# A change to a kernel

A Trainium2 kernel in raw Bass. Each change is traced through the code before it is run; then its result is given, and at the end why.

## The inputs

From the reference program:

~~~python
D_MODEL = 1024
BATCH = 1
SEQ = 256
DEPTH = 1
RMS_EPS = 1e-6
N_BRANCHES = 3
MIX_WIDTH = D_MODEL
ATT_HEAD_DIM = 64
ATT_HEADS = MIX_WIDTH // ATT_HEAD_DIM
BLOCK_Q = 128
SSD_HEAD_DIM = 64
SSD_HEADS = MIX_WIDTH // SSD_HEAD_DIM
SSD_GROUPS = 4
SSD_HEADS_PER_GROUP = SSD_HEADS // SSD_GROUPS
SSD_STATE = 128
SSD_CONV = 4
SSD_CHUNK = 128
SSD_CONV_DIM = MIX_WIDTH + 2 * SSD_GROUPS * SSD_STATE
ML_HEADS = 4
ML_HEAD_DIM = MIX_WIDTH // ML_HEADS
ML_CONV = 4
ML_CHUNK = 128
N_EXPERT_GROUPS = 8
EXPERTS_PER_GROUP = 8
N_EXPERTS = N_EXPERT_GROUPS * EXPERTS_PER_GROUP
TOP_K = 2
D_EXPERT = D_MODEL // 2
MOE_BLOCK = 128
SPLIT_SIZES = (
    MIX_WIDTH, MIX_WIDTH, MIX_WIDTH, ATT_HEADS,
    MIX_WIDTH, SSD_CONV_DIM, SSD_HEADS,
    MIX_WIDTH, MIX_WIDTH, MIX_WIDTH, ML_HEADS, ML_HEADS, MIX_WIDTH,
    N_BRANCHES * D_MODEL,
)
SPLIT_POINTS = tuple(int(v) for v in np.cumsum(SPLIT_SIZES)[:-1])
IN_WIDTH = int(sum(SPLIT_SIZES))
~~~

The reference program's inputs, by name, type and shape:

~~~text
x: float32 [1, 256, 1024]
norm1_w: float32 [1, 1024]
w_in: float32 [1, 1024, 13352]
att_f_bias: float32 [1, 16]
ssd_conv_w: float32 [1, 4, 2048]
ssd_conv_b: float32 [1, 2048]
ssd_dt_bias: float32 [1, 16]
ssd_a_log: float32 [1, 16]
ssd_d: float32 [1, 16]
ssd_norm_w: float32 [1, 1024]
ml_conv_w: float32 [1, 4, 2048]
ml_conv_b: float32 [1, 2048]
ml_i_bias: float32 [1, 4]
ml_f_bias: float32 [1, 4]
ml_norm_w: float32 [1, 1024]
gate_bias: float32 [1, 3072]
w_branch: float32 [1, 3, 1024, 1024]
w_out: float32 [1, 1024, 1024]
norm2_w: float32 [1, 1024]
w_group: float32 [1, 1024, 8]
b_group: float32 [1, 8]
w_expert_router: float32 [1, 1024, 64]
b_expert_router: float32 [1, 64]
w_gate: float32 [1, 64, 1024, 512]
w_up: float32 [1, 64, 1024, 512]
w_down: float32 [1, 64, 512, 1024]
final_norm_w: float32 [1024]
~~~

## The kernel

This version passes the check below. Parts that the changes do not touch are left out, as marked.

~~~python
from contextlib import ExitStack
import concourse.bass as bass
from concourse import mybir
F32 = mybir.dt.float32
I32 = mybir.dt.int32
U32 = mybir.dt.uint32
ALU = mybir.AluOpType
ACT = mybir.ActivationFunctionType
AX_X = mybir.AxisListType.X
P = 128
EPS = 1e-6
MASKED = -1e30
def plan(D, W):
    blocks, units = [], []
    col = 0
    at = {}
    for name, width in (("aq", D), ("ak", D), ("av", D), ("af", 16), ("z", D), ("xbc", 2 * D), ("dt", 16),
                        ("mq", D), ("mk", D), ("mv", D), ("mi", 4), ("mf", 4), ("mo", D), ("g", 3 * D)):
        at[name] = col
        col += width
    assert col == W
    for name in ("aq", "ak", "av", "xbc", "z", "mq", "mk", "mv", "mo", "g", "br", "out"):
        width = {"xbc": 2 * D, "g": 3 * D, "br": 3 * D}.get(name, D)
        for b in range(width // 512):
            if name == "br":
                blocks.append(("br", b // 2, 512 * (b % 2)))
            elif name == "out":
                blocks.append(("out", 0, 512 * b))
            else:
                blocks.append(("in", 0, at[name] + 512 * b))
            n = len(blocks) - 1
            if name in ("av", "mv", "out"):
                units += [(name, n, t, b) for t in range(2)]
            else:
                units += [(name, n, c, 4 * b + c) for c in range(4)]
    return blocks, units, at
def stages(units):
    first = {}
    for u, unit in enumerate(units):
        first.setdefault(unit[0], u)
    follow = [[] for _ in units]
    u0 = first["xbc"]
    for s in range(18):
        follow[u0 + s] += [(k, s - lag) for lag, k in enumerate(("fox_a", "fox_b", "fox_c")) if 0 <= s - lag < 16]
    u0 = first["mq"]
    for s in range(24):
        if s < 8:
            follow[u0 + s] += [("ssd_x", s)] + ([("ssd_cb", s // 2)] if s % 2 else [])
        if s >= 2:
            h = s - 2
            if h < 16:
                follow[u0 + s] += [("ssd_a", h)]
            if 2 <= h < 18:
                follow[u0 + s] += [("ssd_c", h - 2)]
    follow[first["g"]] += [("ssd_norm", 0)]
    for h in range(4):
        u = first["g"] + 2 + 5 * h
        follow[u] += [("ml_a", h)]
        follow[u + 2] += [("ml_b", h)]
        follow[u + 3] += [("ml_c", h)]
    follow[first["g"] + 22] += [("ml_norm", 0)]
    return follow, first
def build_trunk(nc, x, norm1_w, w_in, att_f_bias, ssd_conv_w, ssd_conv_b, ssd_dt_bias, ssd_a_log, ssd_d,
# ... lines 64 to 66 left out
    D = x.shape[2]
    T = x.shape[1]
    NT = T // P
    KC = D // P
    NE = w_gate.shape[1]
    NG = w_group.shape[2]
    EG = NE // NG
    FE = w_gate.shape[3]
    HC = FE // P
    NR = NG + NE
    SLOT = 32
    assert (D, T, NE, NG, FE) == (1024, 256, 64, 8, 512)
    BLOCKS, UNITS, COL = plan(D, w_in.shape[2])
    FOLLOW, FIRST = stages(UNITS)
    NB = len(BLOCKS)
    RING = 3
    BANKS = 3
    NU = len(UNITS)
    LAST = {unit[1]: u for u, unit in enumerate(UNITS)}
    CONSTS = 23
    PAR_IN = 16 * 20
    SMALL_GL = 4
    ML_NEG, ML_W = 4, 4
    RV_RSTD, RV_H2T, RV_GSUB, RV_VD, RV_OHM, RV_POS, RV_ITC, RV_ITEMS = 2, (3, 5), 12, 22, 26, 35, 50, 60
    RA_H2, RA_LGT = (3, 4), 5
    FIN_SQ, FIN_OUT = (5, 10), (12, 14)
    ctx = ExitStack()
    with ctx:
        def sb(name, shape, dt=F32):
            return ctx.enter_context(nc.sbuf_tensor(name, shape, dt))
        def sem(name):
            return ctx.enter_context(nc.semaphore(name))
        xs = sb("xs", [P, NT, D])
# ... lines 100 to 104 left out
        cbm = sb("cbm", [P, 4, 384])
        ident = sb("ident", [P, P])
        tri = sb("tri", [P, P])
        stri = sb("stri", [P, P])
        ones = sb("ones", [P, P])
        mean = sb("mean", [P, P])
        mask01 = sb("mask01", [P, 384])
# ... lines 112 to 117 left out
        wsm = sb("wsm", [P, KC, 40])
        bsm = sb("bsm", [P, 40])
        alog = sb("alog", [P, 16])
        sm = sb("sm", [P, NT, 40])
        smw = sb("smw", [P, 6, NT, 40])
        dtt = sb("dtt", [P, NT, 16])
        gl = sb("gl", [P, NT, 36])
        li = sb("li", [P, NT, 4])
        cum = sb("cum", [P, NT, 36])
        rn = sb("rn", [P, NT, 20])
# ... lines 128 to 142 left out
        hT = r1[:, 8192:10240].rearrange("p (c t) -> p c t", c=KC)
        hN = r1[:, 10240:12288].rearrange("p (t n) -> p t n", t=NT)
        xbcT = r2[:, 0:4096].rearrange("p (c t) -> p c t", c=2 * KC)
# ... lines 146 to 199 left out
        bank = [ctx.enter_context(nc.psum_tensor(f"bank{i}", [P, 512], F32)) for i in range(8)]
        PJ = bank[0:3]
        SC = bank[3:5]
        TR = bank[5]
        OB = bank[6:8]
        ACCB = bank[0:4]
        GAB, GUB, TRB, DNB = bank[4:8]
        par_in = sem("par_in")
        x_in = sem("x_in")
# ... lines 209 to 211 left out
        x1_part = sem("x1_part")
# ... lines 213 to 221 left out
        small_done = sem("small_done")
        small_v = sem("small_v")
        small_a = sem("small_a")
        cum_done = sem("cum_done")
        cum_ready = sem("cum_ready")
# ... lines 227 to 233 left out
        fox_masked = sem("fox_masked")
# ... lines 235 to 240 left out
        fox_y = sem("fox_y")
        z_tanh = sem("z_tanh")
        z_out = sem("z_out")
        ssd_turned = sem("ssd_turned")
        ssd_x = sem("ssd_x")
        ssd_cb = sem("ssd_cb")
        ssd_cbm = sem("ssd_cbm")
# ... lines 248 to 297 left out
        CONV = [u for u, unit in enumerate(UNITS) if unit[0] in ("xbc", "mq", "mk")]
# ... lines 299 to 302 left out
        OUT0 = FIRST["out"]
# ... lines 304 to 308 left out
        block = ctx.enter_context(nc.Block())
        def load_expert(sp, e, j):
            sp.dma_start(wg_s[j], w_gate[0, e].rearrange("(p c) n -> p c n", p=P)).then_inc(gu_in[j], 16)
            sp.dma_start(wu_s[j], w_up[0, e].rearrange("(p c) n -> p c n", p=P)).then_inc(gu_in[j], 16)
            sp.dma_start(wd_s[j], w_down[0, e].rearrange("(c p) n -> p c n", p=P)).then_inc(dn_in[j], 16)
        @block.sync
        def _(sp):
            for n, (kind, i, c) in enumerate(BLOCKS):
                if n >= RING:
                    sp.wait_ge(proj, LAST[n - RING] + 1)
                sp.dma_start(ring[:, n % RING, :, :],
                             blk_src[kind](i, c).rearrange("(c p) n -> p c n", p=P)).then_inc(w_in_sem[n % RING], 16)
                if n == UNITS[BR0][1] + RING:
                    sp.wait_ge(proj, BR0 + 1)
                    sp.wait_ge(nrm_y, 16)
                    load_expert(sp, 0, 0)
            sp.wait_ge(proj, NU)
            sp.wait_ge(u_ready, 24)
            sp.dma_start(fw, final_norm_w.rearrange("(a n) -> a n", a=1).to_broadcast([P, D])).then_inc(fw_in, 16)
            load_expert(sp, 1, 1)
            sp.wait_ge(r_v, RV_ITEMS)
            pairs = sp.value_load(npair[0:1, 0:1], min_val=1, max_val=P // 2 - 1)
            with sp.If(pairs > 1):
                with sp.Fori(1, pairs) as i:
                    for j in range(2):
                        e = sp.value_load(eint[0:1, bass.ds(2 * i + j, 1)], min_val=0, max_val=NE - 1)
                        sp.wait_ge(gu_done, 2 * i + (j - 1))
                        sp.dma_start(wg_s[j], w_gate[0, bass.ds(e, 1), :, :].rearrange(
                            "a (p c) n -> p (a c) n", p=P)).then_inc(gu_in[j], 16)
                        sp.dma_start(wu_s[j], w_up[0, bass.ds(e, 1), :, :].rearrange(
                            "a (p c) n -> p (a c) n", p=P)).then_inc(gu_in[j], 16)
                        sp.wait_ge(down_done, 2 * i + (j - 1))
                        sp.dma_start(wd_s[j], w_down[0, bass.ds(e, 1), :, :].rearrange(
                            "a (c p) n -> p (a c) n", p=P)).then_inc(dn_in[j], 16)
            for t in range(NT):
                sp.wait_ge(fin_v, FIN_OUT[t])
                sp.dma_start(out[0, t * P:(t + 1) * P, :], xs[:, t, :]).then_inc(out_done, 16)
            sp.wait_ge(out_done, 16 * NT)
        @block.gpsimd
        def _(pool):
            def aff(t, pattern, op, base_, mult, fill, inp=None):
                return pool.affine_select(out=t, in_=t if inp is None else inp, compare_op=op, fill=fill, base=base_,
                                          pattern=pattern, channel_multiplier=mult)
            pool.memset(ident[:, :], 0.0).then_inc(consts, 1)
            pool.memset(tri[:, :], 1.0).then_inc(consts, 1)
            pool.memset(stri[:, :], 1.0).then_inc(consts, 1)
            pool.memset(ones[:, :], 1.0).then_inc(consts, 1)
            pool.memset(mean[:, :], 1.0 / 256).then_inc(consts, 1)
            pool.memset(mask01[:, :], 1.0).then_inc(consts, 1)
            pool.memset(mneg[:, :], 0.0).then_inc(consts, 1)
            pool.memset(eps[:, :], EPS).then_inc(consts, 1)
            pool.memset(two[:, :], 0.0).then_inc(consts, 1)
            pool.iota(iota[:, :], [[1, P]], base=0, channel_multiplier=0,
                      allow_small_or_imprecise_dtypes=True).then_inc(consts, 1)
            pool.iota(thr[:, :], [[SLOT, 8]], base=0, channel_multiplier=0,
                      allow_small_or_imprecise_dtypes=True).then_inc(consts, 1)
            pool.iota(pidx[:, :], [[0, 1]], base=-2, channel_multiplier=1,
                      allow_small_or_imprecise_dtypes=True).then_inc(consts, 1)
            for q in range(4):
                pool.wait_ge(consts, 12 + q)
                pool.iota(pmod[32 * q:32 * q + 32, :], [[0, 1]], base=0, channel_multiplier=1,
                          allow_small_or_imprecise_dtypes=True).then_inc(consts, 1)
            pool.wait_ge(consts, 16)
            aff(ident[:, :], [[-1, P]], ALU.not_equal, 0, 1, 1.0).then_inc(consts, 1)
            aff(tri[:, :], [[1, P]], ALU.is_ge, 0, -1, 0.0).then_inc(consts, 1)
            aff(stri[:, :], [[1, P]], ALU.is_gt, 0, -1, 0.0).then_inc(consts, 1)
            aff(mask01[:, 0:P], [[1, P]], ALU.is_ge, 0, -1, 0.0).then_inc(consts, 1)
            aff(mask01[:, 256:384], [[1, P]], ALU.is_ge, 0, -1, 0.0).then_inc(consts, 1)
            aff(mneg[:, P:256], [[-1, P]], ALU.is_ge, 0, 1, MASKED).then_inc(consts, 1)
            pool.memset(two[:, 0:2], 1.0).then_inc(consts, 1)
        @block.tensor
        def _(pe):
            pe.wait_ge(consts, CONSTS)
            pe.wait_ge(par_in, PAR_IN)
            for i in range(2):
                mm = pe.transpose(SC[0][:, 104 * i:104 * i + 104], prow[:, i, :], ident[0:104, 0:104])
            mm.then_inc(par_turned, 1)
            for t in range(NT):
                pe.wait_ge(x_norm, t + 1)
                for c in range(KC):
                    b = OB[c // 4]
                    if t and c % 4 == 0:
                        pe.wait_ge(h_ready, 8 * (t - 1) + 4 * (c // 4) + 4)
                    pe.transpose(b[:, P * (c % 4):P * (c % 4) + P], hN[:, t, P * c:P * c + P],
                                 ident[:, :]).then_inc(h_turned, 1)
            pe.wait_ge(h_ready, 16)
            for t in range(NT):
                for c in range(KC):
                    mm = pe.matmul(TR[:, 40 * t:40 * t + 40], hT[:, c, P * t:P * t + P], wsm[:, c, :],
                                   start=(c == 0), stop=(c == KC - 1))
                mm.then_inc(small_done, 1)
            pe.wait_ge(small_v, SMALL_GL)
            pe.matmul(TR[:, 128:164], tri[:, :], gl[:, 0, :], start=True, stop=True)
            pe.matmul(TR[:, 192:228], ones[:, :], gl[:, 0, :], start=True, stop=False)
            pe.matmul(TR[:, 192:228], tri[:, :], gl[:, 1, :], start=False, stop=True).then_inc(cum_done, 1)
            for u, (kind, n, part, chunk) in enumerate(UNITS):
                if kind == "br" and chunk % KC == 0:
                    b = chunk // KC
                    pe.wait_ge(*((fox_y, 8), (nrm_y, 8), (nrm_y, 16))[b])
                if kind == "out" and u == OUT0:
                    pe.wait_ge(u_ready, 24)
# ... lines 410 to 418 left out
                        mm = pe.matmul(pj[:, :], src[:, c, P * part:P * part + P], w[:, c, :], start=f, stop=l)
                    else:
                        rhs = yT[:, chunk // KC, c, :] if kind == "br" else hT[:, c, :]
                        mm = pe.matmul(pj[:, 0:T], w[:, c, P * part:P * part + P], rhs, start=f, stop=l)
                mm.then_inc(proj, 1)
                for stage, h in FOLLOW[u]:
                    if stage == "fox_a":
                        s = SC[h % 2]
                        if h == 0:
                            pe.wait_ge(*FREED[FIRST["xbc"] - 1])
                            pe.wait_ge(cum_ready, 4)
                        if h >= 2:
                            pe.wait_ge(fox_masked, 2 * (h - 1))
                        q = slice(64 * (h % 2), 64 * (h % 2) + 64)
                        for lo, qs, nk in ((0, slice(P, T), T), (T, slice(0, P), P)):
# ... lines 434 to 439 left out
                    elif stage == "fox_b":
# ... lines 441 to 445 left out
                        pe.transpose(TR[:, P:T], p[:, 0:P], ident[:, :])
                        pe.transpose(TR[:, T:384], p[:, P:T], ident[:, :]).then_inc(fox_turned, 1)
                    elif stage == "fox_c":
                        pe.wait_ge(fox_pt, h + 1)
                        if h >= 4 and h % 2 == 0:
                            pe.wait_ge(fox_y, h // 2 - 1)
                        o = OB[(h // 2) % 2][64 * (h % 2):64 * (h % 2) + 64, :]
                        pt = work[:, 4 + h % 2, :]
                        pe.matmul(o[:, 0:T], vN[:, 0, 64 * h:64 * h + 64], pt[:, 0:T], start=True, stop=False)
                        pe.matmul(o[:, P:T], vN[:, 1, 64 * h:64 * h + 64], pt[:, T:384],
                                  start=False, stop=True).then_inc(fox_out, 1)
                    elif stage == "ssd_x":
                        if h == 0:
                            pe.wait_ge(fox_pt, 16)
                            pe.wait_ge(conv_out, 16)
                        else:
                            pe.wait_ge(ssd_x, h)
                            if h > 1:
                                pe.wait_ge(ssd_cbm, h // 2)
                        for t in range(NT):
                            mm = pe.transpose(TR[:, P * t:P * t + P], xbcT[:, h, P * t:P * t + P], ident[:, :])
                        mm.then_inc(ssd_turned, 1)
                    elif stage == "ssd_cb":
                        s = TR
                        pe.wait_ge(ssd_x, 2 * h + 2)
                        pe.matmul(s[:, 0:T], xbcT[:, 8 + h, 0:P], xbcT[:, 12 + h, 0:T], start=True, stop=True)
                        pe.matmul(s[:, T:384], xbcT[:, 8 + h, P:T], xbcT[:, 12 + h, P:T],
                                  start=True, stop=True).then_inc(ssd_cb, 1)
                    elif stage == "ssd_a":
                        s = SC[h % 2]
                        if h >= 2:
                            pe.wait_ge(ssd_seg, 2 * (h - 1))
                        else:
                            pe.wait_ge(fox_masked, 32)
                        for t in range(NT):
                            mm = pe.matmul(s[:, P * t:P * t + P], cum[:, t, 16 + h:17 + h].to_broadcast([P, P]),
                                           ident[:, :], start=True, stop=True)
                        mm.then_inc(ssd_bc, 1)
                    elif stage == "ssd_c":
                        pe.wait_ge(ssd_w, h + 1)
                        pe.wait_ge(ssd_x, h // 2 + 1)
                        if h < 4 and h % 2 == 0:
                            pe.wait_ge(fox_y, 8)
                        elif h % 2 == 0:
                            pe.wait_ge(ssd_y, 2 * (h // 2 - 1))
                        o = OB[(h // 2) % 2][64 * (h % 2):64 * (h % 2) + 64, :]
                        w2 = work[:, 4 + h % 2, :]
                        pe.matmul(o[:, 0:T], xdt[:, 0, 64 * h:64 * h + 64], w2[:, 0:T], start=True, stop=False)
                        pe.matmul(o[:, P:T], xdt[:, 1, 64 * h:64 * h + 64], w2[:, T:384],
                                  start=False, stop=True).then_inc(ssd_out, 1)
                    elif stage in ("ssd_norm", "ml_norm"):
                        k = 0 if stage == "ssd_norm" else 1
# ... lines 498 to 583 left out
            def gather():
                for c in range(KC):
                    for t in range(NT):
                        mm = pe.matmul(GAB[:, 64 * c:64 * c + 64], h2p[:, t, c, :], pick[:, t, :],
                                       start=(t == 0), stop=(t == NT - 1))
                mm.then_inc(gathered, 1)
# ... lines 590 to 625 left out
                            r = slice(32 * g, 32 * g + 32)
                            mm = pe.matmul(ACCB[g][:, T * t:T * t + T], comb[r, j, P * t:P * t + P], ysb[r, j, :],
                                           start=False, stop=True, skip_group_check=True)
                    mm.then_inc(comb_done, 1)
        @block.scalar
        def _(act):
            for t in range(NT):
                act.dma_start(xs[:, t, :], x[0, t * P:(t + 1) * P, :]).then_inc(x_in, 16)
            rows = ((0, 0, norm1_w[0], KC), (0, 8, ssd_conv_w[0].rearrange("k n -> (k n)"), 64),
                    (0, 72, ssd_conv_b[0], 16), (0, 88, ssd_norm_w[0], 8), (0, 96, ml_norm_w[0], 8),
                    (1, 0, ml_conv_w[0].rearrange("k n -> (k n)"), 64), (1, 64, ml_conv_b[0], 16),
                    (1, 80, gate_bias[0], 24))
            for i, r, src, n in rows:
                act.dma_start(prow[r:r + n, i, :], src.rearrange("(r p) -> r p", p=P)).then_inc(par_in, 16)
            act.dma_start(n2[:, :], norm2_w[0].rearrange("(p c) -> p c", p=P)).then_inc(par_in, 16)
            col = 0
            for name, n, bias in (("af", 16, att_f_bias), ("dt", 16, ssd_dt_bias), ("mi", 4, ml_i_bias),
                                  ("mf", 4, ml_f_bias)):
                act.dma_start(wsm[:, :, col:col + n],
                              lay[:, COL[name]:COL[name] + n].rearrange("(c p) n -> p c n", p=P)).then_inc(par_in, 16)
                act.dma_start(bsm[:, col:col + n], bias[0:1, :].to_broadcast([P, n])).then_inc(par_in, 16)
                col += n
            act.dma_start(alog[:, :], ssd_a_log[0:1, :].to_broadcast([P, 16])).then_inc(par_in, 16)
            for i in range(2):
                with nc.allow_non_contiguous_dma("eight values"):
                    act.dma_start(dsk[64 * i:64 * i + 64, :],
                                  ssd_d[0:1, :].rearrange("a (c two) -> a c two", two=2)[:, :, i]
                                  .to_broadcast([64, KC])).then_inc(par_in, 16)
            with nc.allow_non_contiguous_dma("router weights"):
                act.dma_start(wrt[:, :, 0:NG], w_group[0].rearrange("(p c) n -> p c n", p=P)).then_inc(rt_in, 16)
# ... lines 656 to 658 left out
                act.dma_start(brt[NG:NR, :], b_expert_router.rearrange("a n -> n a")).then_inc(rt_in, 16)
            act.wait_ge(consts, CONSTS)
            for t in range(NT):
                act.wait_ge(x_sq, t + 1)
                act.activation(ss[:, 2 + t:3 + t], ss[:, t:t + 1], ACT.Sqrt, bias=eps[:, :], scale=1.0 / D)\
                    .then_inc(astep, 1)
            act.wait_ge(small_v, 2)
            act.activation(smw[:, 1, :, :], smw[:, 0, :, :], ACT.Exp, scale=-1.0).then_inc(small_a, 1)
            act.wait_ge(par_in, PAR_IN)
            act.activation(alog[:, :], alog[:, :], ACT.Exp).then_inc(small_a, 1)
            act.wait_ge(small_v, 3)
            act.activation(smw[:, 3, :, :], smw[:, 2, :, :], ACT.Ln).then_inc(small_a, 1)
            act.wait_ge(par_ready, 3)
            def tanh_of(u):
                i = conv_no[u]
                act.wait_ge(conv_sum, i + 1)
                if i >= 3:
                    act.wait_ge(conv_out, i - 2)
                act.activation(thb[:, i % 3, :], acc[:, i % 3, :], ACT.Tanh).then_inc(conv_tanh, 1)
            for u, (kind, n, part, chunk) in enumerate(UNITS):
# ... lines 679 to 681 left out
                if kind == "aq":
                    act.activation(qT[:, chunk, :], pj[:, 0:T], ACT.Copy, scale=64 ** -0.5).then_inc(kept, 1)
                elif kind == "ak":
                    act.activation(kT[:, chunk, :], pj[:, 0:T], ACT.Copy).then_inc(kept, 1)
# ... lines 686 to 689 left out
                elif kind == "z":
                    i = u - Z0
                    if i >= 2:
                        act.wait_ge(z_out, i - 1)
                    act.activation(work[:, 8 + i % 2, 0:T], pj[:, 0:T], ACT.Tanh, scale=0.5).then_inc(z_tanh, 1)
                elif kind == "g":
                    if u == G0:
                        act.wait_ge(ssd_y, 16)
                    act.activation(gT[:, chunk, :], pj[:, 0:T], ACT.Tanh, bias=pc[:, 1, 80 + chunk:81 + chunk],
                                   scale=0.5).then_inc(kept, 1)
                elif u in conv_no:
                    i = conv_no[u]
                    w0, b0, wi, ch = (8, 72, 0, chunk) if kind == "xbc" else (0, 64, 1, chunk + (8 if kind == "mk" else 0))
                    if i >= 3:
                        act.wait_ge(conv_out, i - 2)
                    act.activation(acc[:, i % 3, :], pj[:, 0:T], ACT.Identity, bias=pc[:, wi, b0 + ch:b0 + ch + 1],
                                   scale=pc[:, wi, w0 + 48 + ch:w0 + 49 + ch]).then_inc(conv_pre, 1)
                if u and u - 1 in conv_no:
                    tanh_of(u - 1)
                for stage, h in FOLLOW[u]:
                    if stage == "fox_a":
                        act.wait_ge(fox_negmax, h + 1)
                        if h >= 2:
                            act.wait_ge(fox_turned, h - 1)
                        b = h % 2
                        act.activation(work[:, 2 + b, 0:T], work[:, b, 0:T], ACT.Exp, bias=nmx[:, b, 1:2],
                                       accum_out=rsum[:, b, 1:2]).then_inc(fox_exp, 1)
                        act.activation(work[:, 2 + b, T:384], work[:, b, T:384], ACT.Exp, bias=nmx[:, b, 0:1],
                                       accum_out=rsum[:, b, 0:1]).then_inc(fox_exp, 1)
                    elif stage == "fox_b":
                        act.wait_ge(fox_turned, h + 1)
                        if h >= 2:
                            act.wait_ge(fox_out, h - 1)
                        act.activation(work[:, 4 + h % 2, :], TR[:, 0:384], ACT.Copy).then_inc(fox_pt, 1)
                    elif stage == "ssd_a":
                        act.wait_ge(ssd_seg, 2 * h + 2)
                        if h >= 2:
                            act.wait_ge(ssd_w, h - 1)
                        act.activation(work[:, 2 + h % 2, :], work[:, h % 2, :], ACT.Exp).then_inc(ssd_exp, 1)
                    elif stage in ("ssd_norm", "ml_norm"):
                        k = 0 if stage == "ssd_norm" else 1
# ... lines 731 to 791 left out
        def _(dve):
            steps = 0
            def step(ins):
                nonlocal steps
                steps += 1
                ins.then_inc(dstep, 1)
                dve.wait_ge(dstep, steps)
            def recip_rms(t):
                step(dve.reciprocal(ss[:, 4 + t:5 + t], ss[:, 2 + t:3 + t]))
# ... lines 801 to 805 left out
            dve.wait_ge(par_turned, 1)
            dve.tensor_copy(pc[:, 0, :], SC[0][:, 0:104]).then_inc(par_ready, 1)
            dve.tensor_scalar(pc[:, 1, :], SC[0][:, 104:208], 0.5, None, ALU.mult).then_inc(par_ready, 1)
            dve.wait_ge(par_ready, 2)
            dve.tensor_scalar(pc[:, 0, 8:88], pc[:, 0, 8:88], 0.5, None, ALU.mult).then_inc(par_ready, 1)
            dve.wait_ge(par_ready, 3)
            step(dve.tensor_scalar(pc[:, 0, 96:104], pc[:, 0, 96:104], 0.5, None, ALU.mult))
            for t in range(NT):
                dve.wait_ge(astep, t + 1)
                recip_rms(t)
                dve.tensor_scalar(hN[:, t, :], xs[:, t, :], ss[:, 4 + t:5 + t], None, ALU.mult).then_inc(x_norm, 1)
            for t in range(NT):
                for c in range(KC):
                    dve.wait_ge(h_turned, 8 * t + 4 * (c // 4) + 4)
                    dve.tensor_scalar(hT[:, c, P * t:P * t + P], OB[c // 4][:, P * (c % 4):P * (c % 4) + P],
                                      pc[:, 0, c:c + 1], None, ALU.mult).then_inc(h_ready, 1)
            dve.wait_ge(small_done, 2)
            dve.tensor_tensor(sm[:, :, :], TR[:, 0:80].rearrange("p (t n) -> p t n", t=NT),
                              bsm[:, None, :].to_broadcast([P, NT, 40]), ALU.add).then_inc(small_v, 1)
            dve.wait_ge(small_v, 1)
            dve.scalar_tensor_tensor(smw[:, 0, :, :], sm[:, :, :], -1.0, sm[:, :, :], ALU.mult, ALU.max)\
                .then_inc(small_v, 1)
            dve.wait_ge(small_a, 1)
            dve.tensor_scalar(smw[:, 2, :, :], smw[:, 1, :, :], 1.0, None, ALU.add).then_inc(small_v, 1)
            dve.wait_ge(small_v, 3)
            step(dve.scalar_tensor_tensor(smw[:, 4, :, :], smw[:, 2, :, :], -1.0, smw[:, 1, :, :], ALU.add, ALU.subtract))
            dve.wait_ge(small_a, 3)
            step(dve.tensor_tensor(smw[:, 5, :, :], smw[:, 3, :, :], smw[:, 4, :, :], ALU.subtract))
            softplus = smw[:, 5, :, :]
            step(dve.scalar_tensor_tensor(dtt[:, :, :], sm[:, :, 16:32], 0.0, softplus[:, :, 16:32], ALU.max, ALU.add))
            step(dve.scalar_tensor_tensor(gl[:, :, 0:16], sm[:, :, 0:16], 0.0, softplus[:, :, 0:16],
                                          ALU.min, ALU.subtract))
            step(dve.scalar_tensor_tensor(gl[:, :, 32:36], sm[:, :, 36:40], 0.0, softplus[:, :, 36:40],
                                          ALU.min, ALU.subtract))
            dve.scalar_tensor_tensor(gl[:, :, 16:32], dtt[:, :, :], -1.0, alog[:, None, :].to_broadcast([P, NT, 16]),
                                     ALU.mult, ALU.mult).then_inc(small_v, 1)
            dve.wait_ge(cum_done, 1)
            for t in range(NT):
                dve.tensor_copy(cum[:, t, :], TR[:, 128 + 64 * t:164 + 64 * t]).then_inc(cum_ready, 1)
            dve.wait_ge(cum_ready, 2)
            dve.tensor_scalar(rn[:, :, 0:16], cum[:, :, 0:16], -1.0, None, ALU.mult).then_inc(cum_ready, 1)
            dve.tensor_tensor(rn[:, :, 16:20], sm[:, :, 32:36], cum[:, :, 32:36], ALU.subtract).then_inc(cum_ready, 1)
            def silu_of(u):
                i = conv_no[u]
                kind, n, part, chunk = UNITS[u]
                dve.wait_ge(conv_tanh, i + 1)
                dst = {"xbc": xbcT, "mq": qT, "mk": kT}[kind]
                dve.scalar_tensor_tensor(dst[:, chunk, :], thb[:, i % 3, :], 1.0, acc[:, i % 3, :], ALU.add, ALU.mult)\
                    .then_inc(conv_out, 1)
            def ssd_weights(h):
                b = h % 2
                dve.wait_ge(ssd_exp, h + 1)
                dve.wait_ge(ssd_cbm, h // 4 + 1)
                if h >= 2:
                    dve.wait_ge(ssd_out, h - 1)
                dve.tensor_tensor(work[:, 4 + b, :], work[:, 2 + b, :], cbm[:, h // 4, :], ALU.mult).then_inc(ssd_w, 1)
            for u, (kind, n, part, chunk) in enumerate(UNITS):
                pj = PJ[u % BANKS]
                if u in conv_no:
# ... lines 865 to 891 left out
                        step(dve.scalar_tensor_tensor(tmpu[:, u % 2, :], gate, 1.0, pj[:, 0:T], ALU.add, ALU.mult))
                        dve.tensor_tensor(zu[:, oc, :], zu[:, oc, :], tmpu[:, u % 2, :], ALU.add).then_inc(u_ready, 1)
                elif kind == "out":
                    dve.wait_ge(proj, u + 1)
                    xo = xs[:, part, 512 * chunk:512 * chunk + 512]
                    dve.scalar_tensor_tensor(xo, pj[:, :], 0.5, xo, ALU.mult, ALU.add).then_inc(x1_part, 1)
                if u and u - 1 in conv_no:
                    silu_of(u - 1)
                for stage, h in FOLLOW[u]:
                    if stage == "fox_a":
                        b = h % 2
                        dve.wait_ge(fox_scores, h + 1)
                        if h >= 2:
                            dve.wait_ge(fox_exp, 2 * (h - 1))
                        dve.tensor_tensor_reduce(work[:, b, 0:T], SC[b][:, 0:T], mneg[:, :], 1.0, -3e38,
                                                 ALU.add, ALU.max, mx[:, b, 1:2]).then_inc(fox_masked, 1)
                        dve.tensor_tensor_reduce(work[:, b, T:384], SC[b][:, T:384], mneg[:, P:T], 1.0, -3e38,
                                                 ALU.add, ALU.max, mx[:, b, 0:1]).then_inc(fox_masked, 1)
                        dve.wait_ge(fox_masked, 2 * h + 2)
                        dve.tensor_scalar(nmx[:, b, :], mx[:, b, :], -1.0, None, ALU.mult).then_inc(fox_negmax, 1)
                    elif stage == "fox_b":
                        b = h % 2
                        dve.wait_ge(fox_exp, 2 * h + 2)
                        step(dve.reciprocal(rinv[:, b, :], rsum[:, b, :]))
                        p = work[:, 2 + b, :]
                        dve.tensor_scalar(p[:, 0:T], p[:, 0:T], rinv[:, b, 1:2], None, ALU.mult).then_inc(fox_probs, 1)
                        dve.tensor_scalar(p[:, T:384], p[:, T:384], rinv[:, b, 0:1], None, ALU.mult)\
                            .then_inc(fox_probs, 1)
                    elif stage == "fox_c" and h % 2:
                        dve.wait_ge(fox_out, h + 1)
                        dve.tensor_copy(yT[:, 0, h // 2, :], OB[(h // 2) % 2][:, 0:T]).then_inc(fox_y, 1)
                    elif stage == "ssd_x":
                        dve.wait_ge(ssd_turned, h + 1)
                        dve.tensor_tensor(
                            xdt[:, :, P * h:P * h + P].rearrange("p t (a d) -> p t a d", a=2),
                            TR[:, 0:T].rearrange("p (t a d) -> p t a d", t=NT, a=2),
                            dtt[:, :, 2 * h:2 * h + 2, None].to_broadcast([P, NT, 2, 64]), ALU.mult).then_inc(ssd_x, 1)
                    elif stage == "ssd_cb":
                        dve.wait_ge(ssd_cb, h + 1)
                        dve.tensor_tensor(cbm[:, h, :], TR[:, 0:384], mask01[:, :], ALU.mult).then_inc(ssd_cbm, 1)
                    elif stage == "ssd_a":
                        b = h % 2
                        dve.wait_ge(ssd_bc, h + 1)
                        if h >= 2:
                            dve.wait_ge(ssd_exp, h - 1)
                        dve.tensor_scalar(work[:, b, 0:T], SC[b][:, 0:T], cum[:, 0, 16 + h:17 + h], 0.0,
                                          ALU.subtract, ALU.min).then_inc(ssd_seg, 1)
                        dve.tensor_scalar(work[:, b, T:384], SC[b][:, P:T], cum[:, 1, 16 + h:17 + h], 0.0,
                                          ALU.subtract, ALU.min).then_inc(ssd_seg, 1)
                        if h:
                            ssd_weights(h - 1)
# ... lines 943 to 997 left out
                    elif stage == "ml_c":
                        for i in range(2):
                            dve.wait_ge(ml_out, 2 * h + i + 1)
                            dve.tensor_copy(yT[:, 2, 2 * h + i, :], OB[i][:, 0:T]).then_inc(ml_y, 1)
            rv = 0
            def route(ins):
                nonlocal rv
                rv += 1
                ins.then_inc(r_v, 1)
                dve.wait_ge(r_v, rv)
                return rv
            dve.wait_ge(x1_part, 4)
            for t in range(NT):
                dve.tensor_tensor_reduce(bigt, xs[:, t, :], xs[:, t, :], 1.0, 0.0, ALU.mult, ALU.add,
                                         ss[:, t:t + 1]).then_inc(x1_ready, 1)
                dve.wait_ge(x1_ready, t + 1)
            for t in range(NT):
                dve.wait_ge(r_a, t + 1)
# ... lines 1016 to 1028 left out
            def top8(src):
                for t in range(NT):
                    route(dve.max(top[:, t, :], src[:, t, :]))
                    route(dve.max_index(topi[:, t, :], top[:, t, :], src[:, t, :]))
# ... lines 1033 to 1115 left out
            def keep_gathered(i):
                dve.tensor_tensor(xg, GAB[:, :].rearrange("p (c s) -> p c s", c=KC),
                                  n2[:, :, None].to_broadcast([P, KC, 64]), ALU.mult).then_inc(xg_ready, 1)
# ... lines 1119 to 1147 left out
            def fin(ins):
                nonlocal fv
                fv += 1
                ins.then_inc(fin_v, 1)
                dve.wait_ge(fin_v, fv)
                return fv
# ... lines 1154 to 1167 left out
_INS = ["x", "norm1_w", "w_in", "att_f_bias", "ssd_conv_w", "ssd_conv_b", "ssd_dt_bias", "ssd_a_log", "ssd_d",
# ... lines 1169 to 1171 left out
def kernel(**inputs):
# ... lines 1173 to 1177 left out
    for name in _INS:
        a = np.ascontiguousarray(inputs[name])
        arrays[f"in_{name}"] = a
        args.append(nc.dram_tensor(f"in_{name}", a.shape, mybir.dt.from_np(a.dtype), kind="ExternalInput").ap())
    args.append(nc.dram_tensor("out_0", inputs["x"].shape, F32, kind="ExternalOutput").ap())
# ... lines 1183 to 1186 left out
~~~

## The check

Each version is built for the chip and then run in the instruction-level simulator with its race detector on. The run must end, and the outputs must be finite and agree with the reference within bounds. A version can fail by a data race, a semaphore race, a deadlock, NaN or inf, wrong values, a read of memory that it has not written, or a refusal by the build. The simulator fills memory that was never written with NaN and refuses most reads of bytes that still belong to an earlier tile.

## Change 1, to the kernel above

~~~diff
--- before.py
+++ after.py
@@ -29,7 +29,10 @@
             else:
                 blocks.append(("in", 0, at[name] + 512 * b))
             n = len(blocks) - 1
-            if name in ("av", "mv", "out"):
+            if name == "out":
+                if b:
+                    units += [(name, n - 1 + h, t, h) for t in range(2) for h in range(2)]
+            elif name in ("av", "mv"):
                 units += [(name, n, t, b) for t in range(2)]
             else:
                 units += [(name, n, c, 4 * b + c) for c in range(4)]
@@ -39,19 +42,20 @@
     for u, unit in enumerate(units):
         first.setdefault(unit[0], u)
     follow = [[] for _ in units]
+    follow[1].append(("gates", 0))
+    follow[4].append(("sums", 0))
     u0 = first["xbc"]
-    for s in range(18):
-        follow[u0 + s] += [(k, s - lag) for lag, k in enumerate(("fox_a", "fox_b", "fox_c")) if 0 <= s - lag < 16]
+    for s in range(19):
+        follow[u0 + s] += [(k, s - lag) for lag, k in enumerate(("fox_a", "fox_p", "fox_b", "fox_c"))
+                           if 0 <= s - lag < 16]
     u0 = first["mq"]
     for s in range(24):
         if s < 8:
             follow[u0 + s] += [("ssd_x", s)] + ([("ssd_cb", s // 2)] if s % 2 else [])
-        if s >= 2:
-            h = s - 2
-            if h < 16:
-                follow[u0 + s] += [("ssd_a", h)]
-            if 2 <= h < 18:
-                follow[u0 + s] += [("ssd_c", h - 2)]
+        if 0 <= s - 6 < 16:
+            follow[u0 + s] += [("ssd_a", s - 6)]
+        if 0 <= s - 8 < 16:
+            follow[u0 + s] += [("ssd_c", s - 8)]
     follow[first["g"]] += [("ssd_norm", 0)]
     for h in range(4):
         u = first["g"] + 2 + 5 * h
@@ -313,6 +317,8 @@
             sp.dma_start(wd_s[j], w_down[0, e].rearrange("(c p) n -> p c n", p=P)).then_inc(dn_in[j], 16)
         @block.sync
         def _(sp):
+            for t in range(NT):
+                sp.dma_start(xs[:, t, :], x[0, t * P:(t + 1) * P, :]).then_inc(x_in, 16)
             for n, (kind, i, c) in enumerate(BLOCKS):
                 if n >= RING:
                     sp.wait_ge(proj, LAST[n - RING] + 1)
@@ -392,15 +398,6 @@
                     pe.transpose(b[:, P * (c % 4):P * (c % 4) + P], hN[:, t, P * c:P * c + P],
                                  ident[:, :]).then_inc(h_turned, 1)
             pe.wait_ge(h_ready, 16)
-            for t in range(NT):
-                for c in range(KC):
-                    mm = pe.matmul(TR[:, 40 * t:40 * t + 40], hT[:, c, P * t:P * t + P], wsm[:, c, :],
-                                   start=(c == 0), stop=(c == KC - 1))
-                mm.then_inc(small_done, 1)
-            pe.wait_ge(small_v, SMALL_GL)
-            pe.matmul(TR[:, 128:164], tri[:, :], gl[:, 0, :], start=True, stop=True)
-            pe.matmul(TR[:, 192:228], ones[:, :], gl[:, 0, :], start=True, stop=False)
-            pe.matmul(TR[:, 192:228], tri[:, :], gl[:, 1, :], start=False, stop=True).then_inc(cum_done, 1)
             for u, (kind, n, part, chunk) in enumerate(UNITS):
                 if kind == "br" and chunk % KC == 0:
                     b = chunk // KC
@@ -422,7 +419,18 @@
                         mm = pe.matmul(pj[:, 0:T], w[:, c, P * part:P * part + P], rhs, start=f, stop=l)
                 mm.then_inc(proj, 1)
                 for stage, h in FOLLOW[u]:
-                    if stage == "fox_a":
+                    if stage == "gates":
+                        for t in range(NT):
+                            for c in range(KC):
+                                mm = pe.matmul(TR[:, 40 * t:40 * t + 40], hT[:, c, P * t:P * t + P], wsm[:, c, :],
+                                               start=(c == 0), stop=(c == KC - 1))
+                            mm.then_inc(small_done, 1)
+                    elif stage == "sums":
+                        pe.wait_ge(small_v, SMALL_GL)
+                        pe.matmul(TR[:, 128:164], tri[:, :], gl[:, 0, :], start=True, stop=True)
+                        pe.matmul(TR[:, 192:228], ones[:, :], gl[:, 0, :], start=True, stop=False)
+                        pe.matmul(TR[:, 192:228], tri[:, :], gl[:, 1, :], start=False, stop=True).then_inc(cum_done, 1)
+                    elif stage == "fox_a":
                         s = SC[h % 2]
                         if h == 0:
                             pe.wait_ge(*FREED[FIRST["xbc"] - 1])
@@ -457,19 +465,19 @@
                     elif stage == "ssd_x":
                         if h == 0:
                             pe.wait_ge(fox_pt, 16)
+                            pe.wait_ge(fox_y, 8)
                             pe.wait_ge(conv_out, 16)
-                        else:
-                            pe.wait_ge(ssd_x, h)
-                            if h > 1:
-                                pe.wait_ge(ssd_cbm, h // 2)
+                        elif h >= 2:
+                            pe.wait_ge(ssd_x, h - 1)
                         for t in range(NT):
-                            mm = pe.transpose(TR[:, P * t:P * t + P], xbcT[:, h, P * t:P * t + P], ident[:, :])
+                            mm = pe.transpose((TR, OB[0])[h % 2][:, P * t:P * t + P],
+                                              xbcT[:, h, P * t:P * t + P], ident[:, :])
                         mm.then_inc(ssd_turned, 1)
                     elif stage == "ssd_cb":
-                        s = TR
-                        pe.wait_ge(ssd_x, 2 * h + 2)
-                        pe.matmul(s[:, 0:T], xbcT[:, 8 + h, 0:P], xbcT[:, 12 + h, 0:T], start=True, stop=True)
-                        pe.matmul(s[:, T:384], xbcT[:, 8 + h, P:T], xbcT[:, 12 + h, P:T],
+                        if h:
+                            pe.wait_ge(ssd_cbm, h)
+                        pe.matmul(OB[1][:, 0:T], xbcT[:, 8 + h, 0:P], xbcT[:, 12 + h, 0:T], start=True, stop=True)
+                        pe.matmul(OB[1][:, T:384], xbcT[:, 8 + h, P:T], xbcT[:, 12 + h, P:T],
                                   start=True, stop=True).then_inc(ssd_cb, 1)
                     elif stage == "ssd_a":
                         s = SC[h % 2]
@@ -484,8 +492,10 @@
                     elif stage == "ssd_c":
                         pe.wait_ge(ssd_w, h + 1)
                         pe.wait_ge(ssd_x, h // 2 + 1)
-                        if h < 4 and h % 2 == 0:
-                            pe.wait_ge(fox_y, 8)
+                        if h == 0:
+                            pe.wait_ge(ssd_x, 8)
+                        elif h == 2:
+                            pe.wait_ge(ssd_cbm, 4)
                         elif h % 2 == 0:
                             pe.wait_ge(ssd_y, 2 * (h // 2 - 1))
                         o = OB[(h // 2) % 2][64 * (h % 2):64 * (h % 2) + 64, :]
@@ -629,8 +639,6 @@
                     mm.then_inc(comb_done, 1)
         @block.scalar
         def _(act):
-            for t in range(NT):
-                act.dma_start(xs[:, t, :], x[0, t * P:(t + 1) * P, :]).then_inc(x_in, 16)
             rows = ((0, 0, norm1_w[0], KC), (0, 8, ssd_conv_w[0].rearrange("k n -> (k n)"), 64),
                     (0, 72, ssd_conv_b[0], 16), (0, 88, ssd_norm_w[0], 8), (0, 96, ml_norm_w[0], 8),
                     (1, 0, ml_conv_w[0].rearrange("k n -> (k n)"), 64), (1, 64, ml_conv_b[0], 16),
@@ -662,12 +670,6 @@
                 act.wait_ge(x_sq, t + 1)
                 act.activation(ss[:, 2 + t:3 + t], ss[:, t:t + 1], ACT.Sqrt, bias=eps[:, :], scale=1.0 / D)\
                     .then_inc(astep, 1)
-            act.wait_ge(small_v, 2)
-            act.activation(smw[:, 1, :, :], smw[:, 0, :, :], ACT.Exp, scale=-1.0).then_inc(small_a, 1)
-            act.wait_ge(par_in, PAR_IN)
-            act.activation(alog[:, :], alog[:, :], ACT.Exp).then_inc(small_a, 1)
-            act.wait_ge(small_v, 3)
-            act.activation(smw[:, 3, :, :], smw[:, 2, :, :], ACT.Ln).then_inc(small_a, 1)
             act.wait_ge(par_ready, 3)
             def tanh_of(u):
                 i = conv_no[u]
@@ -707,7 +709,13 @@
                 if u and u - 1 in conv_no:
                     tanh_of(u - 1)
                 for stage, h in FOLLOW[u]:
-                    if stage == "fox_a":
+                    if stage == "gates":
+                        act.wait_ge(small_v, 2)
+                        act.activation(smw[:, 1, :, :], smw[:, 0, :, :], ACT.Exp, scale=-1.0).then_inc(small_a, 1)
+                        act.activation(alog[:, :], alog[:, :], ACT.Exp).then_inc(small_a, 1)
+                        act.wait_ge(small_v, 3)
+                        act.activation(smw[:, 3, :, :], smw[:, 2, :, :], ACT.Ln).then_inc(small_a, 1)
+                    elif stage == "fox_a":
                         act.wait_ge(fox_negmax, h + 1)
                         if h >= 2:
                             act.wait_ge(fox_turned, h - 1)
@@ -819,32 +827,6 @@
                     dve.wait_ge(h_turned, 8 * t + 4 * (c // 4) + 4)
                     dve.tensor_scalar(hT[:, c, P * t:P * t + P], OB[c // 4][:, P * (c % 4):P * (c % 4) + P],
                                       pc[:, 0, c:c + 1], None, ALU.mult).then_inc(h_ready, 1)
-            dve.wait_ge(small_done, 2)
-            dve.tensor_tensor(sm[:, :, :], TR[:, 0:80].rearrange("p (t n) -> p t n", t=NT),
-                              bsm[:, None, :].to_broadcast([P, NT, 40]), ALU.add).then_inc(small_v, 1)
-            dve.wait_ge(small_v, 1)
-            dve.scalar_tensor_tensor(smw[:, 0, :, :], sm[:, :, :], -1.0, sm[:, :, :], ALU.mult, ALU.max)\
-                .then_inc(small_v, 1)
-            dve.wait_ge(small_a, 1)
-            dve.tensor_scalar(smw[:, 2, :, :], smw[:, 1, :, :], 1.0, None, ALU.add).then_inc(small_v, 1)
-            dve.wait_ge(small_v, 3)
-            step(dve.scalar_tensor_tensor(smw[:, 4, :, :], smw[:, 2, :, :], -1.0, smw[:, 1, :, :], ALU.add, ALU.subtract))
-            dve.wait_ge(small_a, 3)
-            step(dve.tensor_tensor(smw[:, 5, :, :], smw[:, 3, :, :], smw[:, 4, :, :], ALU.subtract))
-            softplus = smw[:, 5, :, :]
-            step(dve.scalar_tensor_tensor(dtt[:, :, :], sm[:, :, 16:32], 0.0, softplus[:, :, 16:32], ALU.max, ALU.add))
-            step(dve.scalar_tensor_tensor(gl[:, :, 0:16], sm[:, :, 0:16], 0.0, softplus[:, :, 0:16],
-                                          ALU.min, ALU.subtract))
-            step(dve.scalar_tensor_tensor(gl[:, :, 32:36], sm[:, :, 36:40], 0.0, softplus[:, :, 36:40],
-                                          ALU.min, ALU.subtract))
-            dve.scalar_tensor_tensor(gl[:, :, 16:32], dtt[:, :, :], -1.0, alog[:, None, :].to_broadcast([P, NT, 16]),
-                                     ALU.mult, ALU.mult).then_inc(small_v, 1)
-            dve.wait_ge(cum_done, 1)
-            for t in range(NT):
-                dve.tensor_copy(cum[:, t, :], TR[:, 128 + 64 * t:164 + 64 * t]).then_inc(cum_ready, 1)
-            dve.wait_ge(cum_ready, 2)
-            dve.tensor_scalar(rn[:, :, 0:16], cum[:, :, 0:16], -1.0, None, ALU.mult).then_inc(cum_ready, 1)
-            dve.tensor_tensor(rn[:, :, 16:20], sm[:, :, 32:36], cum[:, :, 32:36], ALU.subtract).then_inc(cum_ready, 1)
             def silu_of(u):
                 i = conv_no[u]
                 kind, n, part, chunk = UNITS[u]
@@ -895,10 +877,39 @@
                     dve.wait_ge(proj, u + 1)
                     xo = xs[:, part, 512 * chunk:512 * chunk + 512]
                     dve.scalar_tensor_tensor(xo, pj[:, :], 0.5, xo, ALU.mult, ALU.add).then_inc(x1_part, 1)
+                    dve.wait_ge(x1_part, u - OUT0 + 1)
                 if u and u - 1 in conv_no:
                     silu_of(u - 1)
                 for stage, h in FOLLOW[u]:
-                    if stage == "fox_a":
+                    if stage == "gates":
+                        dve.wait_ge(small_done, 2)
+                        dve.tensor_tensor(sm[:, :, :], TR[:, 0:80].rearrange("p (t n) -> p t n", t=NT),
+                                          bsm[:, None, :].to_broadcast([P, NT, 40]), ALU.add).then_inc(small_v, 1)
+                        dve.wait_ge(small_v, 1)
+                        dve.scalar_tensor_tensor(smw[:, 0, :, :], sm[:, :, :], -1.0, sm[:, :, :], ALU.mult, ALU.max)\
+                            .then_inc(small_v, 1)
+                        dve.wait_ge(small_a, 1)
+                        dve.tensor_scalar(smw[:, 2, :, :], smw[:, 1, :, :], 1.0, None, ALU.add).then_inc(small_v, 1)
+                        dve.wait_ge(small_v, 3)
+                        step(dve.scalar_tensor_tensor(smw[:, 4, :, :], smw[:, 2, :, :], -1.0, smw[:, 1, :, :], ALU.add, ALU.subtract))
+                        dve.wait_ge(small_a, 3)
+                        step(dve.tensor_tensor(smw[:, 5, :, :], smw[:, 3, :, :], smw[:, 4, :, :], ALU.subtract))
+                        softplus = smw[:, 5, :, :]
+                        step(dve.scalar_tensor_tensor(dtt[:, :, :], sm[:, :, 16:32], 0.0, softplus[:, :, 16:32], ALU.max, ALU.add))
+                        step(dve.scalar_tensor_tensor(gl[:, :, 0:16], sm[:, :, 0:16], 0.0, softplus[:, :, 0:16],
+                                                      ALU.min, ALU.subtract))
+                        step(dve.scalar_tensor_tensor(gl[:, :, 32:36], sm[:, :, 36:40], 0.0, softplus[:, :, 36:40],
+                                                      ALU.min, ALU.subtract))
+                        dve.scalar_tensor_tensor(gl[:, :, 16:32], dtt[:, :, :], -1.0, alog[:, None, :].to_broadcast([P, NT, 16]),
+                                                 ALU.mult, ALU.mult).then_inc(small_v, 1)
+                    elif stage == "sums":
+                        dve.wait_ge(cum_done, 1)
+                        for t in range(NT):
+                            dve.tensor_copy(cum[:, t, :], TR[:, 128 + 64 * t:164 + 64 * t]).then_inc(cum_ready, 1)
+                        dve.wait_ge(cum_ready, 2)
+                        dve.tensor_scalar(rn[:, :, 0:16], cum[:, :, 0:16], -1.0, None, ALU.mult).then_inc(cum_ready, 1)
+                        dve.tensor_tensor(rn[:, :, 16:20], sm[:, :, 32:36], cum[:, :, 32:36], ALU.subtract).then_inc(cum_ready, 1)
+                    elif stage == "fox_a":
                         b = h % 2
                         dve.wait_ge(fox_scores, h + 1)
                         if h >= 2:
@@ -909,7 +920,7 @@
                                                  ALU.add, ALU.max, mx[:, b, 0:1]).then_inc(fox_masked, 1)
                         dve.wait_ge(fox_masked, 2 * h + 2)
                         dve.tensor_scalar(nmx[:, b, :], mx[:, b, :], -1.0, None, ALU.mult).then_inc(fox_negmax, 1)
-                    elif stage == "fox_b":
+                    elif stage == "fox_p":
                         b = h % 2
                         dve.wait_ge(fox_exp, 2 * h + 2)
                         step(dve.reciprocal(rinv[:, b, :], rsum[:, b, :]))
@@ -924,11 +935,11 @@
                         dve.wait_ge(ssd_turned, h + 1)
                         dve.tensor_tensor(
                             xdt[:, :, P * h:P * h + P].rearrange("p t (a d) -> p t a d", a=2),
-                            TR[:, 0:T].rearrange("p (t a d) -> p t a d", t=NT, a=2),
+                            (TR, OB[0])[h % 2][:, 0:T].rearrange("p (t a d) -> p t a d", t=NT, a=2),
                             dtt[:, :, 2 * h:2 * h + 2, None].to_broadcast([P, NT, 2, 64]), ALU.mult).then_inc(ssd_x, 1)
                     elif stage == "ssd_cb":
                         dve.wait_ge(ssd_cb, h + 1)
-                        dve.tensor_tensor(cbm[:, h, :], TR[:, 0:384], mask01[:, :], ALU.mult).then_inc(ssd_cbm, 1)
+                        dve.tensor_tensor(cbm[:, h, :], OB[1][:, 0:384], mask01[:, :], ALU.mult).then_inc(ssd_cbm, 1)
                     elif stage == "ssd_a":
                         b = h % 2
                         dve.wait_ge(ssd_bc, h + 1)
@@ -1006,7 +1017,6 @@
                 ins.then_inc(r_v, 1)
                 dve.wait_ge(r_v, rv)
                 return rv
-            dve.wait_ge(x1_part, 4)
             for t in range(NT):
                 dve.tensor_tensor_reduce(bigt, xs[:, t, :], xs[:, t, :], 1.0, 0.0, ALU.mult, ALU.add,
                                          ss[:, t:t + 1]).then_inc(x1_ready, 1)
~~~

### Trace

1. Hunks in order.
- `plan`: the four `out` units become (t0,h0), (t0,h1), (t1,h0), (t1,h1) over blocks n-1 and n.
- `stages`: adds `gates` after unit 1 and `sums` after unit 4. Fox gains `fox_p` and a lag of 3. `ssd_a` and `ssd_c` start four steps later.
- SP: issues the `x` loads on `x_in`. The same loads are removed from ACT.
- PE: gate and cumulative matmuls move into the unit loop (bank TR, `small_done`, `small_v`, `cum_done`).
- PE: `ssd_x` alternates TR and OB[0], `ssd_cb` uses OB[1], and the `ssd_c` waits change.
- ACT: Exp, Exp, Ln move into `gates`, and the direct `par_in` wait goes.
- DVE: the gate and sum arithmetic moves. `x1_part` is waited on per unit, `fox_b` becomes `fox_p`, and the ssd reads follow the new banks.

2. Unit order. `aq` is 0..7, `ak` 8..15, `av` 16..19, `xbc` 20..35, `z` 36..43, `mq` 44..51, `mk` 52..59, `mv` 60..63, `mo` 64..71, `g` 72..95. At `out`, `b` = 1 gives `n - 1 + h` = the two out blocks. Is a block missing from `LAST`? Block n-1 gets the third unit and block n the fourth, so no. Both must be resident together, and a ring of three holds them. No further block of `BLOCKS` is loaded after them, so no later block reuses their slots. The `w_in_sem` wait is in lines left out; any wait by block number still has its target, since every block is loaded. PE reads `P * part` with part = t, and DVE writes `xs[:, part, 512 * chunk...]` with chunk = h: four distinct quarters, each once.

3. Is x1 complete before the norm? `dve.wait_ge(x1_part, u - OUT0 + 1)` runs 1, 2, 3, 4. The fourth replaces the removed wait for 4 exactly. Only DVE is shown incrementing it.

4. `x` loads. Who reads `xs` first? DVE, in lines left out, behind `x_in`. Both DMAs still come from one issuing engine onto the same semaphore with the same totals. The Trainium skill's DMA page warns that two in-flight DMAs on one semaphore can fill each other's count. That structure is unchanged in kind by moving both from ACT to SP, both hardware-generated; only the intermediate wait, unseen, bears on it. No new writer of `xs` appears.

5. `gates`. PE issues units 0 and 1, then matmuls into TR[0:80], with `small_done` reaching 2. `hT` is covered by `h_ready` 16, and `wsm` by PE's `par_in` wait. DVE reads TR, `small_v` 1 then 2. ACT at unit 1 has already copied units 0 and 1, then waits for 2; `small_a` reaches 2 after both Exps. DVE waits 1, gives `small_v` 3, ACT gives `small_a` 3, DVE finishes with 4. Is `alog` loaded when ACT reads it, now that the `par_in` wait is gone? `small_v` 2 follows `small_done` 2, which follows PE's `pe.wait_ge(par_in, PAR_IN)`. The chain closes it. DVE reads `alog` after `small_a` 3.

6. Does it deadlock? PE units 3 and 4 reuse the banks of 0 and 1, both drained by ACT before it enters `gates`. `sums` waits for `small_v` 4, which needs only ACT and DVE at unit 1. PE then writes TR[128:228], DVE having read 0:80 earlier. `cum_ready` reaches 4, and `fox_a` 0 at unit 20 waits for it, so TR is free before the fox transposes.

7. Fox, steps 0..18, units 20..38. At step h: a(h), p(h-1), b(h-2), c(h-3).
- h = 0: only a. h = 1: DVE p(0) waits `fox_exp` 2, issued at step 0.
- h = 2: ACT a(2) overwrites work[2], waiting for `fox_turned` 1. PE gives that in b(0) of the same step, after a(2)'s scores, needing `fox_masked` 2 and probabilities of head 0 from DVE step 1. No cycle.
- h = 8: ACT b(6) waits `fox_out` 5, that is head 4, from PE step 7. PE c(5) needs `fox_pt` 6, from ACT step 7.
- Last: c(15) at step 18, unit 38, before `mq` at 44.

8. Does the extra lag overwrite `rsum`? ACT a(h) writes rsum[b] after `fox_negmax` h+1. DVE issues that at step h, after p(h-2) at step h-1, whose reciprocal `step` has waited to completion. `rinv[b]` is rewritten in p(h) after `fox_exp` of h, which follows `fox_turned` h-1, hence `fox_probs` of h-2 provided b waits on it (lines 441 to 445, left out). work[4+b] is guarded by `fox_out`. OB reuse at c(4) waits `fox_y` 1. These hold.

9. `ssd_x` banks. h = 0 waits `fox_pt` 16 (TR) and the added `fox_y` 8 (OB[0] and OB[1]), plus `conv_out` 16. h = 1 takes OB[0], free by the same wait. h = 2 takes TR, waiting `ssd_x` 1. h = 3: OB[0], `ssd_x` 2. h = 7: `ssd_x` 6, head 5 read. DVE selects with the same `h % 2`. Two-bank rotation is right.

10. `ssd_cb`. h = 0 needs OB[1], free; h = 1 waits `ssd_cbm` 1; h = 3 waits 3. The 384 columns fit a 512-column bank. The two `start=True` matmuls cover disjoint columns and neither accumulates later, so cleared bits cost nothing.

11. `ssd_c`, steps 8..23. h = 0 writes OB[0] after `ssd_x` 8, so head 7's read of OB[0] is done. h = 1 uses the same bank's upper half after it on PE. h = 2 writes OB[1] after `ssd_cbm` 4. h = 4 waits `ssd_y` 2. Could the DVE lag starve it? c(0) needs `ssd_w` 1, from weights(0) in a(1) at step 7. c(14) at step 22 needs weights(14) from a(15) at step 21. The call for head 15 is in lines left out; the a-to-c lag is still two steps, so its relative place is the same.

12. Does the later end (unit 67) meet something new? It now overlaps `mo` units 64..67, where it formerly ended at 63. If `mo` lands in memory aliased with `xdt` or `xbcT`, that would race; the aliases are in lines left out. The printed `g` guard `act.wait_ge(ssd_y, 16)` shows that `g` is protected explicitly, and `ssd_norm` at 72 still follows. SC reuse by ssd_a(0), ssd_a(1) keeps `fox_masked` 32.

13. New stage names. ACT and DVE already passed unhandled stages such as `ssd_cb` on ACT and `ssd_norm` order is kept; the tail of PE's chain is left out. No printed branch catches `fox_p` on PE.

14. Weighing. No printed line gives a fault. The riskiest new access is PE writing OB[0] and OB[1] for ssd_x and ssd_cb between fox and ssd_c, closed by `fox_y` 8 on entry and by `ssd_x` 8 and `ssd_cbm` 4 on exit. The residue is the hidden aliasing around `mo`. The forecast is a pass.

Verdict before the run: it passes the check (chance of passing: 80 in 100).

### Result

The version passed the check.

## Why change 1 passed

A near version failed with a data race:

~~~text
PsumBankConflict: PSUM bank conflict (core 0): DVE READ(bank5) and the earlier PE WRITE(bank5) both use PSUM bank 5, partitions 0-31, and nothing orders them: the earlier instruction is PE instruction #569 and engine DVE is only synchronized with PE instructions through #559.
Prior Instruction I-978 :  PE Matmult out=[dt.float32@bank5_set+384:[[512, 128], [1, 128]]] in=[dt.float32@ident_set:[[128, 128], [1, 128]], dt.float32@r2_set+384:[[6144, 128], [1, 128]]] start_tensor_calc=True stop_tensor_calc=True is_transpose=True tile_size=(128, 128) tile_position=(0, 0)  update:S[ssd_turned]++1
[cut]
~~~

From that version to this one (the hunks that bear on the fault; 3 others are left out):

~~~diff
--- before.py
+++ after.py
@@ -468,18 +466,17 @@
                         if h == 0:
                             pe.wait_ge(fox_pt, 16)
+                            pe.wait_ge(fox_y, 8)
                             pe.wait_ge(conv_out, 16)
                         elif h >= 2:
                             pe.wait_ge(ssd_x, h - 1)
                         for t in range(NT):
-                            mm = pe.transpose(TR[:, T * (h % 2) + P * t:T * (h % 2) + P * t + P],
+                            mm = pe.transpose((TR, OB[0])[h % 2][:, P * t:P * t + P],
                                               xbcT[:, h, P * t:P * t + P], ident[:, :])
                         mm.then_inc(ssd_turned, 1)
                     elif stage == "ssd_cb":
                         if h:
-                            pe.wait_ge(ssd_cbm, 2 * h)
-                        else:
-                            pe.wait_ge(fox_masked, 32)
-                        pe.matmul(SC[0][:, T:2 * T], xbcT[:, 8 + h, 0:P], xbcT[:, 12 + h, 0:T], start=True, stop=True)
-                        pe.matmul(SC[1][:, T:384], xbcT[:, 8 + h, P:T], xbcT[:, 12 + h, P:T],
+                            pe.wait_ge(ssd_cbm, h)
+                        pe.matmul(OB[1][:, 0:T], xbcT[:, 8 + h, 0:P], xbcT[:, 12 + h, 0:T], start=True, stop=True)
+                        pe.matmul(OB[1][:, T:384], xbcT[:, 8 + h, P:T], xbcT[:, 12 + h, P:T],
                                   start=True, stop=True).then_inc(ssd_cb, 1)
                     elif stage == "ssd_a":
@@ -937,12 +936,9 @@
                         dve.tensor_tensor(
                             xdt[:, :, P * h:P * h + P].rearrange("p t (a d) -> p t a d", a=2),
-                            TR[:, T * (h % 2):T * (h % 2) + T].rearrange("p (t a d) -> p t a d", t=NT, a=2),
+                            (TR, OB[0])[h % 2][:, 0:T].rearrange("p (t a d) -> p t a d", t=NT, a=2),
                             dtt[:, :, 2 * h:2 * h + 2, None].to_broadcast([P, NT, 2, 64]), ALU.mult).then_inc(ssd_x, 1)
                     elif stage == "ssd_cb":
                         dve.wait_ge(ssd_cb, h + 1)
-                        dve.tensor_tensor(cbm[:, h, 0:T], SC[0][:, T:2 * T], mask01[:, 0:T], ALU.mult)\
-                            .then_inc(ssd_cbm, 1)
-                        dve.tensor_tensor(cbm[:, h, T:384], SC[1][:, T:384], mask01[:, T:384], ALU.mult)\
-                            .then_inc(ssd_cbm, 1)
+                        dve.tensor_tensor(cbm[:, h, :], OB[1][:, 0:384], mask01[:, :], ALU.mult).then_inc(ssd_cbm, 1)
                     elif stage == "ssd_a":
                         b = h % 2
~~~

The easiest place to break is `ssd_x`, where PE turns the next head while DVE still reads the last one. In this version `(TR, OB[0])[h % 2]` gives adjacent heads different banks. `pe.wait_ge(ssd_x, h - 1)` holds head 2 until DVE has read head 0 out of TR, and head 3 until head 1 has left OB[0]. The new `pe.wait_ge(fox_y, 8)` frees OB beforehand.

The near version had the same wait, but put both heads in TR at `T * (h % 2) + P * t`. Head 1 had no wait for DVE's read of head 0. The message's write is `bank5_set+384`, which is 256 + 128, from `r2_set+384`, also 256 + 128: head 1, t = 1. PE #569 is ten instructions after #559, which matches eight projection matmuls and two transposes. The read is likely DVE's `ssd_x` of head 0, which waits only for `ssd_turned` 1.

The rule is in the message and in the Trainium skill's PSUM page: two engines on one bank and quadrant must be ordered, even on disjoint columns. The older kernel was protected by `pe.wait_ge(ssd_x, h)`. The near version also put `ssd_cb` into the SC banks beside `ssd_a`; whether that conflicts too is not run.

The trace in hindsight. The forecast was right. Step 9 decided it: head 2 waits `ssd_x` 1, head 3 waits 2, head 7 waits 6, and DVE selects the same bank. It did not say that separate columns of one bank would fail, which is the near version's fault. Steps 10 and 11 rightly close OB[1] and the entry of `ssd_c`.

Steps 2, 4, 8, 11, 12 and 13 rested partly on left-out lines: the weight waits, the `x_in` wait, the `fox_probs` wait, the last `ssd_weights` call, the aliases near `mo`, and PE's last branches. The pass settles these for the checker only. How the shared `x_in` increments behave on a chip stays open.

To carry over. When a wait is loosened so that PE may write the next PSUM result while DVE reads the previous one, check that the two lie in different banks or quadrants, since disjoint columns of one bank and quadrant still conflict. Then check that the wait covers the last reader of the bank being reused.
